# A change to a kernel

A Trainium2 kernel in raw Bass. Each change is traced through the code before it is run; then its result is given, and at the end why.

## The inputs

From the reference program:

~~~python
D_MODEL = 1024
BATCH = 1
SEQ = 512
DEPTH = 1
CHUNK = 128
SGU_HEADS = 8
SGU_HEAD_DIM = D_MODEL // SGU_HEADS
SGU_WIDTH = SGU_HEADS * SGU_HEAD_DIM
POOL_WINDOWS = (2, 4, 8, 16)
POOL_GROUPS = len(POOL_WINDOWS)
POOL_WIDTH = D_MODEL
POOL_GROUP_DIM = POOL_WIDTH // POOL_GROUPS
N_BRANCHES = 2
SPLIT_SGU = 2 * SGU_WIDTH
SPLIT_POOL = SPLIT_SGU + POOL_WIDTH
IN_WIDTH = SPLIT_POOL + N_BRANCHES * D_MODEL
N_EXPERTS = 16
N_EXPERT_GROUPS = 4
EXPERTS_PER_GROUP = N_EXPERTS // N_EXPERT_GROUPS
TOP_K = 2
D_EXPERT = D_MODEL // 2
N_MOD = 6
EPS = 1e-6
kernel_name = 'hybrid_sgu_pool_grouped_moe_adaln'
_drawn_inputs = setup_inputs
def setup_inputs(seed: int = 0) -> dict:
    key = jax.random.key(seed)
    ks = jax.random.split(key, 24)
    f32 = jnp.float32
    nrm = lambda k, shape, s: jax.random.normal(k, shape, f32) * s
    L, D = DEPTH, D_MODEL
    return {
        'x': nrm(ks[0], (BATCH, SEQ, D), 1.0),
        'c': nrm(ks[1], (BATCH, D), 1.0),
        'w_ada': nrm(ks[2], (L, D, N_MOD * D), 0.5 * D ** -0.5),
        'b_ada': nrm(ks[3], (L, N_MOD * D), 0.02),
        'norm_mix_g': 1.0 + nrm(ks[4], (L, D), 0.02),
        'w_in': nrm(ks[5], (L, D, IN_WIDTH), D ** -0.5),
        'v_norm_g': 1.0 + nrm(ks[6], (L, SGU_WIDTH), 0.02),
        'sgu_w': nrm(ks[7], (L, SGU_HEADS, CHUNK, CHUNK), CHUNK ** -0.5),
        'sgu_b': 1.0 + nrm(ks[8], (L, SGU_HEADS, CHUNK), 0.1),
        'pool_w': nrm(ks[9], (L, POOL_GROUPS, POOL_GROUP_DIM, POOL_GROUP_DIM), POOL_GROUP_DIM ** -0.5),
        'pool_scale': 1.0 + nrm(ks[10], (L, POOL_WIDTH), 0.1),
        'w_branch_a': nrm(ks[11], (L, SGU_WIDTH, D), SGU_WIDTH ** -0.5),
        'w_branch_b': nrm(ks[12], (L, POOL_WIDTH, D), POOL_WIDTH ** -0.5),
        'w_out': nrm(ks[13], (L, D, D), D ** -0.5),
        'norm_ffn_g': 1.0 + nrm(ks[14], (L, D), 0.02),
        'router_w': nrm(ks[15], (D, N_EXPERTS), D ** -0.5),
        'router_bias': nrm(ks[16], (N_EXPERTS,), 0.01),
        'w_exp_gate': nrm(ks[17], (L, N_EXPERTS, D, D_EXPERT), D ** -0.5),
        'w_exp_up': nrm(ks[18], (L, N_EXPERTS, D, D_EXPERT), D ** -0.5),
        'w_exp_down': nrm(ks[19], (L, N_EXPERTS, D_EXPERT, D), D_EXPERT ** -0.5),
        'final_norm_g': 1.0 + nrm(ks[20], (D,), 0.02),
    }
def setup_inputs(seed=0):
    import zlib
    import numpy as np
    out = dict(_drawn_inputs(seed))
    spreads = {}
    factors = {'norm_mix_g': 6.159,
     'v_norm_g': 17.753,
     'final_norm_g': 8.116,
     'norm_ffn_g': 8.0,
     'router_bias': 4.248}
    for name, (base, spread) in spreads.items():
        noise = np.random.default_rng([zlib.crc32(name.encode()), seed]).standard_normal(out[name].shape)
        drawn = base * np.exp(spread * noise) if base else spread * noise
        out[name] = jnp.asarray(drawn.astype(out[name].dtype))
    for name, factor in factors.items():
        out[name] = (out[name] * factor).astype(out[name].dtype)
    return out
~~~

## The kernel

This version passes the check below. Parts that the changes do not touch are left out, as marked.

~~~python
from contextlib import ExitStack
import concourse.bass as bass
from concourse import mybir
F32 = mybir.dt.float32
F32R = mybir.dt.float32r
I32 = mybir.dt.int32
ALU = mybir.AluOpType
ACT = mybir.ActivationFunctionType
AX_X = mybir.AxisListType.X
ds = bass.ds
P = 128
SEQ = 512
NT = SEQ // P
D = 1024
ND = D // P
NH = 8
E = 16
EG = 4
FE = D // 2
NF = FE // P
WINDOWS = (2, 4, 8, 16)
EPS = 1e-6
CH = 2048
CC = CH // ND
RING_A = 4
RING = 6
V0, U0, P0, G0, O0 = 0, 4, 8, 12, 28
M0 = 32
RAW_ADA = 8
RAW_V = RAW_ADA
RAW_G = RAW_V + G0
ADA_PLACE = (0, 1, 2, 3, 5, 6, 8, 9)
V_PLACE = (4, 7, 10, 11)
V_SPLIT = (0, 2, 1, 3)
RAW_O = RAW_G + 32
TILES_MAX = E + 8
LAST_BANK = 2
TAIL = 3
SKIP = 2048
LEAST = 1.1754943508222875e-38
FIN_X = (2, 4, 6, 8)
def tokens_moe_kernel(nc, A, out):
# ... lines 43 to 52 left out
    hf_dram = nc.dram_tensor("hf_rows", (SEQ, D), F32, kind="Internal").ap()
    y_dram = nc.dram_tensor("expert_rows", (2 * SEQ, D), F32, kind="Internal").ap()
# ... lines 55 to 57 left out
    with ctx:
        def sb(name, shape, dt=F32):
            return ctx.enter_context(nc.sbuf_tensor(name, shape, dt))
        def sem(name):
            return ctx.enter_context(nc.semaphore(name))
        ps = ctx.enter_context(nc.psum_tensor("ps", [P, 8, 512], F32))
        ident = sb("ident", [P, P])
        ones = sb("ones", [P, P])
        before = sb("before", [P, P])
# ... lines 67 to 69 left out
        with nc.sbuf_tensor("hT", [P, 2, ND, SEQ], F32R) as hT:
# ... lines 71 to 74 left out
        with nc.sbuf_tensor("below_tail", [P, 3 * D], F32), nc.sbuf_tensor("tail_sel", [P, TAIL, SEQ], F32R) as tail_sel:
            pass
        with nc.sbuf_tensor("below_sel", [P, 3 * D], F32), nc.sbuf_tensor("sel", [P, NT, P], F32R) as sel:
            pass
        with nc.sbuf_tensor("below_first", [P, D], F32), nc.sbuf_tensor("first_lo", [P, ND, P], F32R) as first_lo:
            pass
        work = sb("work", [P, 5 * D])
        mx = sb("mx", [P, NT * D])
        with nc.sbuf_tensor("first_hi", [P, ND, P], F32R) as first_hi:
# ... lines 84 to 168 left out
        sel_ready, idx_mm, idx_ready, gathered, hg_t, hg_hi, hg_lo = map(
            sem, ("sel_ready", "idx_mm", "idx_ready", "gathered", "hg_t", "hg_hi", "hg_lo"))
        silu_ready, a_ready, a_trans, aT_hi, aT_lo, y_ready, dest_ready, scattered = map(
            sem, ("silu_ready", "a_ready", "a_trans", "aT_hi", "aT_lo", "y_ready", "dest_ready", "scattered"))
        gfin_in, fin_x, fin_sq, fin_gain, fin_rms_ready, fin_ready, fin_scaled, out_done = map(
            sem, ("gfin_in", "fin_x", "fin_sq", "fin_gain", "fin_rms_ready", "fin_ready", "fin_scaled", "out_done"))
# ... lines 175 to 188 left out
        def small(n):
            at[0] += n
            return rt[:, at[0] - n:at[0]]
# ... lines 192 to 204 left out
        def mix_hi(act, activation, i):
            for j in range(2):
                m = 2 * (3 - i) + j
                act.wait_ge(mix_mm, 2 * i + j + 1)
                activation(yb[:, 0, m, :], ps[:, 2 * i + j, :], ACT.Copy,
                           scale=cols[:, 24 + m:25 + m]).then_inc(yb_hi, 1)
        def mix_lo(dve, V, i):
            for j in range(2):
                m = 2 * (3 - i) + j
                dve.wait_ge(yb_hi, 2 * i + j + 1)
                V.scalar_tensor_tensor(out=yb[:, 1, m, :], in0=ps[:, 2 * i + j, :], scalar=cols[:, 24 + m:25 + m],
                                       in1=yb[:, 0, m, :].bitcast(F32), op0=ALU.mult,
                                       op1=ALU.subtract).then_inc(yb_lo, 1)
        def turned(act, activation, t):
            for half in range(2):
                act.wait_ge(hf_t, 2 * t + half + 1)
                if t >= 2:
                    act.wait_ge(logits_mm, t - 1)
                activation(hfT[:, t % 2, 4 * half:4 * half + 4, :].rearrange("p k m -> p (k m)"),
                           ps[:, 5 * (t % 2) + half, :], ACT.Copy).then_inc(hfT_ready, 1)
        block = ctx.enter_context(nc.Block())
        def split_slot(n):
            if n == M0 - 1:
                return 4
            if n < U0:
                return V_SPLIT[n]
            return n % 2 if n < M0 else (n - M0 + 2) % RING
        def raw_place(n):
            if n < U0:
                r = V_PLACE[n]
            else:
                r = RAW_V + n if n < G0 else (RAW_O + n - O0 if n >= O0 else None)
            return r % RING_A, 16 * (r // RING_A + 1)
        def wait_reg(engine, semaphore, value, least=1):
            if not isinstance(value, int):
                value = engine.to_reg(value)
            engine.wait_ge(semaphore, least)
            engine.wait_ge(semaphore, value)
        @block.sync
        def _(sp):
            def load(slot, src, k):
                sp.dma_start(raw[:, slot, :].rearrange("p (k n) -> p k n", k=k), src).then_inc(landed[slot], 16)
# ... lines 247 to 253 left out
            def load_ada(i):
                block, kh = i // 2, i % 2
                c0 = D * (1 - block % 2) + 512 * (block // 2)
                load(ADA_PLACE[i] % RING_A, w_ada[:, 4 * kh:4 * kh + 4, c0:c0 + 512], 4)
            def load_v(n):
                half, kh = n % 2, n // 2
                load(V_PLACE[n] % RING_A, w_in[:, 4 * kh:4 * kh + 4, D + half * 512:D + half * 512 + 512], 4)
# ... lines 261 to 295 left out
            sp.dma_start(raw[:, 4, :].rearrange("p (a n) -> p a n", n=256),
                         A["pool_w"][0].rearrange("g (k p) n -> p (g k) n", p=P)).then_inc(wpool_in, 16)
            with sp.Fori(0, 4) as q:
                for j, (w, c0) in enumerate(((w_in, 3 * D), (w_a, 0), (w_in, 4 * D), (w_b, 0))):
                    wait_reg(sp, lo_ready, q * 4 + (P0 + 1 + j))
# ... lines 301 to 331 left out
            def part(i, table, chunks, source):
                new = sp.value_load(weights_of[0:1, 0, ds(table, 1)], min_val=0, max_val=1)
                again = sp.value_load(weights_of[0:1, 1, ds(table, 1)], min_val=0, max_val=1)
                with sp.If(new > 0):
                    for c in chunks:
                        wait_reg(sp, lo_ready, i * 6 + (25 + c))
                        src, k = source(c)
                        load(c, src.rearrange("a p k f -> (a p) k f"), k)
                with sp.If(again > 0):
                    for c in chunks:
                        wait_reg(sp, lo_ready, i * 6 + (25 + c))
                        sp.dma_start(signal[:, c, :], A["router_bias"]).then_inc(landed[c], 16)
            sp.wait_ge(tiles_ready, 1)
            tiles = sp.value_load(expert_of[0:1, 31:32], min_val=0, max_val=7) + E
            with sp.Fori(2, tiles) as i:
                e = sp.value_load(expert_of[0:1, ds(i, 1)], min_val=0, max_val=E - 1)
                e_prev = sp.value_load(expert_of[0:1, ds(i - 1, 1)], min_val=0, max_val=E - 1)
                part(i, i, range(4), lambda c: ((w_gate if c < 2 else w_up)[ds(e, 1), :, 4 * (c % 2):4 * (c % 2) + 4, :],
                                                4))
                part(i, i - 1, range(4, RING), lambda c: (w_down[ds(e_prev, 1), :, 2 * (c - 4):2 * (c - 4) + 2, :], 2))
            e = sp.value_load(expert_of[0:1, ds(tiles - 1, 1)], min_val=0, max_val=E - 1)
            for c in range(2):
                wait_reg(sp, lo_ready, tiles * 6 + (25 + c))
                load(c, w_down[ds(e, 1), :, 2 * c:2 * c + 2, :].rearrange("a p k f -> (a p) k f"), 2)
            wait_reg(sp, gathered, tiles * 16 + 16)
            sp.dma_start(gfin, A["final_norm_g"].partition_broadcast(P)).then_inc(gfin_in, 16)
            for i, t in enumerate((0, 1, 3)):
                sp.wait_ge(fin_ready, i + 1)
                sp.dma_start(out_rows[:, t, :], x_tiles[:, t, :]).then_inc(out_done, 16)
            sp.wait_ge(out_done, 16 * NT)
        @block.gpsimd
        def _(pool):
            g = nc.gpsimd
            g.memset(wsT, 0.0).then_inc(zero_row, 1)
            g.memset(ident[:, :], 0.0)
            g.memset(ones[:, :], 1.0)
            g.memset(before[:, :], 1.0)
            g.memset(base[:, :], 0.0)
            g.memset(eps_col[:, :], EPS)
            g.memset(half_eps[:, :], -0.5 * EPS)
            g.memset(beats[:, :, :], 1.0)
            g.iota(iota_i[:, :], pattern=[[1, P]], base=1, channel_multiplier=0)
            g.iota(tok_i[:, :], pattern=[[P, NT]], base=0, channel_multiplier=1).then_inc(pool_step, 1)
            pool.wait_ge(pool_step, 1)
            g.affine_select(out=ident[:, :], in_=ident[:, :], compare_op=ALU.not_equal, fill=1.0, base=0,
                            pattern=[[-1, P]], channel_multiplier=1).then_inc(consts, 1)
# ... lines 378 to 397 left out
            pool.dma_start(macc_b[0:1, :], A["b_ada"][:, 2 * D:6 * D]).then_inc(bb_in, 16)
            def gather(j):
                if isinstance(j, int) and j == 0:
                    pool.wait_ge(first_ready, 1)
                else:
                    wait_reg(pool, idx_ready, j + 1)
                    wait_reg(pool, hg_t, j, 0)
                g.indirect_dma_start(out=hg, out_offset=None, in_=hf_dram,
                                     in_offset=bass.IndirectOffsetOnAxis(ap=tok_idx[:, 0:1], axis=0),
                                     bounds_check=SEQ - 1, oob_is_err=False).then_inc(gathered, 16)
            def scatter(j):
                wait_reg(pool, y_ready, j + 1)
                wait_reg(pool, dest_ready, j + 1)
                g.indirect_dma_start(out=y_dram, out_offset=bass.IndirectOffsetOnAxis(ap=dest_now[:, 0:1], axis=0),
                                     in_=y, in_offset=None, bounds_check=2 * SEQ - 1,
                                     oob_is_err=False).then_inc(scattered, 16)
            for c in range(2):
                pool.wait_ge(hi_ready, M0 + c + 1)
                pool.wait_ge(lo_ready, M0 + c)
                g.tensor_tensor(wsplit[:, c + 2, 1, :], raw[:, c + 2, :], wsplit[:, c + 2, 0, :].bitcast(F32),
                                ALU.subtract).then_inc(lo_ready, 1)
            pool.wait_ge(row_ready, 4)
            for t in range(NT - 1):
                pool.wait_ge(hf_scaled, t + 1)
                g.tensor_tensor(hf[:, t, :], hf[:, t, :], shf, ALU.add).then_inc(hf_ready, 1)
            pool.wait_ge(hf_saved, 16 * NT)
            pool.wait_ge(logits_mm, NT)
            g.memset(hg, 0.0).then_inc(hg_zero, 1)
            pool.wait_ge(hg_zero, 1)
            for j in range(4):
                gather(j)
            pool.wait_ge(y_zero, 16 * NT)
            scatter(0)
            pool.wait_ge(tiles_ready, 1)
            tiles = pool.value_load(expert_of[0:1, 31:32], min_val=0, max_val=7) + E
            with pool.Fori(2, tiles - 2) as i:
                gather(i + 2)
                scatter(i - 1)
            gather(tiles)
            wait_reg(pool, gathered, tiles * 16 + 16)
            wait_reg(pool, scattered, tiles * 16 - 48)
            for t in range(NT):
                pool.dma_start(x_tiles[:, t, :], y_pairs[t][:, 0:D], accum_op=ALU.add).then_inc(y_in[t], 16)
            for t in range(NT):
                pool.wait_ge(y_in[t], 16)
                pool.dma_start(x_tiles[:, t, :], y_pairs[t][:, D:2 * D], accum_op=ALU.add).then_inc(y_in[t], 16)
            pool.wait_ge(gfin_in, 16)
            pool.wait_ge(fin_x, FIN_X[2])
            g.tensor_tensor(scaled, x_tiles[:, 2, :], gfin, ALU.mult).then_inc(fin_gain, 1)
        @block.scalar
        def _(act):
            A_ = nc.scalar.activation
            def hi(n, slot, count, used=None):
                act.wait_ge(landed[slot], count)
                if used is not None:
                    act.wait_ge(chunk_used, used)
                A_(wsplit[:, n, 0, :], raw[:, slot, :], ACT.Copy).then_inc(hi_ready, 1)
            def square_root(col, n):
                A_(root[:, 0:n], stats[:, col:col + n], ACT.Sqrt, bias=eps_col[:, 0:1],
                   scale=1.0 / D).then_inc(rooted, 1)
            def root_table(use):
                A_(root[:, NT + use:NT + use + 1], eps_col[:, :], ACT.Sqrt)
# ... lines 460 to 477 left out
            def h_affine(k):
                act.wait_ge(gain_ready, k // 4 + 1)
                x_k = ps[:, 4 + k, :] if k < 4 else xT_late[:, k - 4, :]
                A_(x_k, x_k, ACT.Identity, scale=gain[:, k:k + 1], bias=mod_cols[:, k:k + 1]).then_inc(h_aff, 1)
            def h_high(k):
                x_k = ps[:, 4 + k, :] if k < 4 else xT_late[:, k - 4, :]
                act.wait_ge(h_aff, k + 1)
                A_(hT[:, 0, k, :], x_k, ACT.Copy).then_inc(h_hi, 1)
            def h_half(k0):
                h_affine(k0)
                for k in range(k0, k0 + 4):
                    if k < k0 + 3:
                        h_affine(k + 1)
                    h_high(k)
# ... lines 492 to 545 left out
            mix_hi(act, A_, 3)
            with act.Fori(0, 4) as q:
                def hi_next(j):
                    act.wait_ge(landed[(j + 1) % 4], (q * 2 + (RAW_G // 4 + 1 + (2 if j == 3 else 0))) * 16)
                    act.wait_ge(chunk_used, q * 4 + (G0 + j))
                    A_(wsplit[:, (j + 1) % 2, 0, :], raw[:, (j + 1) % 4, :], ACT.Copy).then_inc(hi_ready, 1)
# ... lines 552 to 585 left out
            def rows_hi(j):
                act.wait_ge(hg_t, j + 1)
                A_(hgT[:, 0, :, :].rearrange("p k m -> p (k m)"), ps[:, 2:4, :].rearrange("p b n -> p (b n)"),
                   ACT.Copy).then_inc(hg_hi, 1)
            def silu(i, gate_used):
                act.wait_ge(chunk_used, gate_used)
                act.wait_ge(a_ready, i)
                A_(act_g, ps[:, 0, :], ACT.Silu).then_inc(silu_ready, 1)
            def a_hi(i):
                act.wait_ge(a_trans, i + 1)
                A_(aT[:, 0, :, :].rearrange("p k m -> p (k m)"), ps[:, 4, :], ACT.Copy).then_inc(aT_hi, 1)
            def first_rows_hi():
                for half in range(2):
                    act.wait_ge((first_t, hg_t)[half], 1)
                    A_(first_hi[:, 4 * half:4 * half + 4, :].rearrange("p k m -> p (k m)"), ps[:, 2 + half, :],
                       ACT.Copy).then_inc((first_hi_half, hg_hi)[half], 1)
            def tile(i, gate_used, second=False):
                def hi_c(c):
                    act.wait_ge(landed[c], (i + (2, 2, 3, 3, 2, 2)[c] + (13 if c < 4 else 0)) * 16)
                    act.wait_ge(chunk_used, i * 6 + (31 + c))
                    A_(wsplit[:, c, 0, :], raw[:, c, :], ACT.Copy).then_inc(hi_ready, 1)
                hi_c(0)
                hi_c(1)
                silu(i, gate_used)
                if second:
                    rows_hi(i + 1)
                hi_c(2)
                hi_c(3)
                if not second:
                    rows_hi(i + 1)
                hi_c(4)
                hi_c(5)
                a_hi(i)
            first_rows_hi()
            tile(0, M0 + 2, True)
            tile(1, 6 + 32)
            act.wait_ge(tiles_ready, 1)
            tiles = act.value_load(expert_of[0:1, 31:32], min_val=0, max_val=7) + E
            with act.Fori(2, tiles - 1) as i:
                tile(i, i * 6 + 32)
            def last_hi(c):
                act.wait_ge(landed[c], tiles * 16 + 14 * 16)
                act.wait_ge(chunk_used, tiles * 6 + (25 + c))
                A_(wsplit[:, c, 0, :], raw[:, c, :], ACT.Copy).then_inc(hi_ready, 1)
# ... lines 630 to 659 left out
        def _(dve):
            V = nc.vector
            steps = [0]
            def step(ins):
                steps[0] += 1
                ins.then_inc(chain, 1)
            def done():
                dve.wait_ge(chain, steps[0])
            def lo(n, slot):
                V.tensor_tensor(wsplit[:, n, 1, :], raw[:, slot, :], wsplit[:, n, 0, :].bitcast(F32),
                                ALU.subtract).then_inc(lo_ready, 1)
            def lo_n(n, slot):
                dve.wait_ge(hi_ready, n + 1)
                lo(split_slot(n), slot)
# ... lines 674 to 690 left out
            def root_inverse(col, n, count):
                m, half, z = stats[:, col:col + n], nrm[:, 0:n], nrm[:, NT:NT + n]
                step(V.tensor_scalar(half, m, -0.5 / D, -0.5 * EPS, ALU.mult, ALU.add))
                dve.wait_ge(rooted, count)
                step(V.reciprocal(z, root[:, 0:n]))
                done()
                step(V.tensor_tensor(m, z, z, ALU.mult))
                done()
                step(V.tensor_tensor(m, m, half, ALU.mult))
                done()
                step(V.scalar_tensor_tensor(out=m, in0=m, scalar=1.5, in1=z, op0=ALU.add, op1=ALU.mult))
                done()
            def root_inverse_1(t):
                m, half, z, q = stats[:, 24 + t:25 + t], nrm[:, 0:1], nrm[:, NT:NT + 1], nrm[:, 2 * NT:2 * NT + 1]
                step(V.tensor_scalar(half, m, -0.5 / D, -0.5 * EPS, ALU.mult, ALU.add))
                dve.wait_ge(rooted, 2 + t)
                step(V.reciprocal(z, root[:, t:t + 1]))
                done()
                step(V.scalar_tensor_tensor(out=q, in0=z, scalar=half, in1=z, op0=ALU.mult, op1=ALU.mult))
                done()
                step(V.scalar_tensor_tensor(out=m, in0=q, scalar=1.5, in1=z, op0=ALU.add, op1=ALU.mult))
                done()
            def ada(acc, slot, a):
                for k in range(ND):
                    ins = V.scalar_tensor_tensor(out=acc, in0=raw[:, slot, k * CC:(k + 1) * CC],
                                                 scalar=c_silu[:, k:k + 1], in1=acc, op0=ALU.mult, op1=ALU.add)
                    if k < ND - 1:
                        ins.then_inc(ada_step, 1)
                        dve.wait_ge(ada_step, a * (ND - 1) + (k + 1))
                    else:
                        ins.then_inc(ada_used, 1)
# ... lines 722 to 744 left out
            def modulation(h, bank):
                c = slice(4 * h, 4 * h + 4)
                c8 = slice(8 + 4 * h, 12 + 4 * h)
                dve.wait_ge(mod_mm, h + 1)
                step(V.tensor_tensor(mod_cols[:, c8], ps[:, bank, 0:4], cols[:, 40 + 4 * h:44 + 4 * h], ALU.add))
                step(V.tensor_tensor(mod_cols[:, c], ps[:, bank, 4:8], cols[:, 32 + 4 * h:36 + 4 * h], ALU.add))
                done()
                V.scalar_tensor_tensor(out=gain[:, c], in0=mod_cols[:, c8], scalar=1.0, in1=cols[:, c8],
                                       op0=ALU.add, op1=ALU.mult).then_inc(gain_ready, 1)
            def h_low(k):
                dve.wait_ge(h_hi, k + 1)
                V.tensor_tensor(hT[:, 1, k, :], ps[:, 4 + k, :] if k < 4 else xT_late[:, k - 4, :],
                                hT[:, 0, k, :].bitcast(F32), ALU.subtract).then_inc(h_lo, 1)
# ... lines 758 to 776 left out
            for n in range(V0, G0):
                if n >= U0 - 1:
                    lo_n(n + 1, (RAW_V + n + 1) % RING_A)
                if n == U0:
# ... lines 781 to 785 left out
                    for t in range(NT):
                        V.tensor_scalar(v[:, t * D:(t + 1) * D], v[:, t * D:(t + 1) * D], stats[:, 16 + t:17 + t],
                                        None, ALU.subtract).then_inc(v_centred, 1)
                    dve.wait_ge(v_square, NT)
                    inv_rms(20, NT)
                    for t in range(NT):
                        V.tensor_scalar(v[:, t * D:(t + 1) * D], v[:, t * D:(t + 1) * D], stats[:, 20 + t:21 + t],
                                        None, ALU.mult).then_inc(v_ready, 1)
                if n == P0:
                    dve.wait_ge(bsb_in, 16)
# ... lines 796 to 839 left out
            def merged_lo(k):
                dve.wait_ge(m_hi, k + 1)
                V.tensor_tensor(hT[:, 1, k, :], merged[:, k, :], hT[:, 0, k, :].bitcast(F32),
                                ALU.subtract).then_inc(m_lo, 1)
            def gate_round(q, last=False):
                def lo_next(j):
                    dve.wait_ge(hi_ready, q * 4 + (G0 + j + 2))
                    lo((j + 1) % 2, (j + 1) % 4)
                def ada_next(j):
                    dve.wait_ge(landed[j], (q * 2 + (RAW_G // 4 + 2)) * 16)
                    ada(macc_b[:, ds(q * (4 * CC) + j * CC, CC)], j, q * 4 + j)
# ... lines 851 to 899 left out
            def residual(t, half):
                b = 4 - 4 * half + t
                step(V.tensor_tensor(ps[:, b, :], ps[:, b, :], gm[:, half * 512:half * 512 + 512], ALU.mult))
                done()
                x_h = x_tiles[:, t, half * 512:half * 512 + 512]
                V.tensor_tensor(x_h, ps[:, b, :], x_h, ALU.add).then_inc(x2_half, 1)
            def normed(t):
                dve.wait_ge(sq2, t + 1)
                root_inverse_1(t)
                V.scalar_tensor_tensor(out=hf[:, t, :], in0=x_tiles[:, t, :], scalar=stats[:, 24 + t:25 + t],
                                       in1=gff, op0=ALU.mult, op1=ALU.mult).then_inc(hf_scaled, 1)
            lo_n(O0 + 3, 3)
            def mixed(t, half):
                if t < NT - 1:
                    dve.wait_ge(o_tile, 2 * t + half + 1)
                else:
                    dve.wait_ge(chunk_used, M0 - 1 + half)
                residual(t, half)
# ... lines 918 to 930 left out
            step(V.tensor_scalar(r_4c, tok_f[:, :], 2.0, float(-SKIP), ALU.mult, ALU.add))
            step(V.tensor_scalar(info[:, :, :, 0], tok_f[:, :].unsqueeze(2).broadcast_to([P, NT, E]), float(-SKIP), None,
                                 ALU.add))
            step(V.memset(r_m_all[:, NT * E:], 0.0))
# ... lines 935 to 954 left out
            def rank(values, n, result):
                pair = [P, n, EG, EG]
                mine = values.unsqueeze(3).broadcast_to(pair)
                other = values.unsqueeze(2).broadcast_to(pair)
                step(V.tensor_tensor(r_ge[:, 0:n], other, mine, ALU.subtract))
                done()
                step(V.tensor_tensor(r_ge[:, 0:n], r_ge[:, 0:n], beats[:, :, :].unsqueeze(1).broadcast_to(pair),
                                     ALU.is_ge))
                done()
                step(V.tensor_reduce(result, r_ge[:, 0:n], AX_X, ALU.add))
                done()
# ... lines 966 to 969 left out
            step(V.scalar_tensor_tensor(out=r_m, in0=r_top, scalar=2.0, in1=r_sel, op0=ALU.is_lt, op1=ALU.mult))
            step(V.tensor_scalar(r_top, r_top, 2.0, None, ALU.is_lt))
            done()
            step(V.tensor_reduce(r_gs, r_m.rearrange("p (g e) -> p g e", e=EG), AX_X, ALU.add))
# ... lines 974 to 1002 left out
            dve.wait_ge(first_mm, 1)
            V.tensor_scalar(tok_idx[:, :], ps[:, 7, 0:1], float(SKIP), None, ALU.add).then_inc(first_ready, 1)
            step(V.tensor_tensor(r_p3, r_p3, r_4.unsqueeze(2).broadcast_to(te), ALU.mult))
            done()
            step(V.tensor_copy(info[:, :, :, 2], r_p3))
            done()
            V.tensor_tensor(info[:, :, :, 3], r_p3, info[:, :, :, 2].bitcast(F32),
                            ALU.subtract).then_inc(weights_ready, 1)
            V.tensor_scalar(row_dest[:, 0:1], ps[:, 7, 1:2], float(SKIP), None, ALU.add)
            def select(j, e):
                dve.wait_ge(idx_mm, j)
                for t in range(NT):
                    ins = V.tensor_scalar(sel[:, t, :], iota1[:, :], base[:, ds(j, 1)], pos1[:, t, ds(e, 1)],
                                          ALU.add, ALU.is_equal)
                ins.then_inc(sel_ready, 1)
            def indices(j):
                dve.wait_ge(idx_mm, j + 1)
                dve.wait_ge(gathered, j * 16)
                V.tensor_scalar(tok_idx[:, :], ps[:, 7, 0:1], float(SKIP), None, ALU.add)
                V.tensor_reduce(row_w[:, ds(j, 1)], ps[:, 7, 2:4], AX_X, ALU.add)
                V.tensor_scalar(row_dest[:, ds(j, 1)], ps[:, 7, 1:2], float(SKIP), None,
                                ALU.add).then_inc(idx_ready, 1)
            def rows_lo(j):
                dve.wait_ge(hg_hi, j + 1)
                V.tensor_tensor(hgT[:, 1, :, :].rearrange("p k m -> p (k m)"),
                                ps[:, 2:4, :].rearrange("p b n -> p (b n)"),
                                hgT[:, 0, :, :].rearrange("p k m -> p (k m)").bitcast(F32),
                                ALU.subtract).then_inc(hg_lo, 1)
            step(V.tensor_scalar(r_x, r_cnt, float(P), None, ALU.is_gt))
            step(V.tensor_scalar(r_x2, r_cnt, float(2 * P), None, ALU.is_gt))
            step(V.tensor_scalar(r_x3, r_cnt, float(3 * P), None, ALU.is_gt))
            done()
            dve.wait_ge(idx_mm, 1)
            V.tensor_reduce(row_w[:, 0:1], ps[:, 6, 0:2], AX_X, ALU.add).then_inc(idx_ready, 1)
            select(1, 1)
            step(V.tensor_tensor(r_x, r_x, r_x2, ALU.add))
            step(V.tensor_scalar(r_x3, r_x3, 1.0, None, ALU.add))
            done()
            step(V.tensor_tensor(r_x2, r_x, r_x3, ALU.add))
            done()
            step(V.tensor_scalar(r_extra, r_x2[:, 0:1], -1.0 - E, None, ALU.add))
            done()
            step(V.memset(r_x2[:, 0:1], 1.0))
# ... lines 1046 to 1056 left out
            done()
            indices(1)
            for half in range(2):
                dve.wait_ge((first_hi_half, hg_hi)[half], 1)
# ... lines 1061 to 1063 left out
            step(V.tensor_reduce(r_first, r_le, AX_X, ALU.max))
            step(V.tensor_scalar(r_wrap, r_n, float(E), None, ALU.is_ge))
            step(V.tensor_scalar(r_i, iota1[:, 0:TILES_MAX], -1.0, None, ALU.add))
            step(V.tensor_tensor(r_extra, r_extra, r_cum[:, E - 1:E], ALU.add))
            done()
# ... lines 1069 to 1077 left out
            done()
            step(V.tensor_scalar(base[:, 2:TILES_MAX], r_i[:, 2:TILES_MAX], float(P), None, ALU.mult))
            V.tensor_copy(expert_of[:, 31:32], r_extra).then_inc(tiles_ready, 1)
            dve.wait_ge(tiles_ready, 1)
            lo_n(M0 + 3, 5)
            def hidden(i, up_used):
                dve.wait_ge(silu_ready, i + 1)
                dve.wait_ge(chunk_used, up_used)
                dve.wait_ge(a_trans, i)
                V.tensor_tensor(a_t, ps[:, 1, :], act_g, ALU.mult).then_inc(a_ready, 1)
            def a_lo(i):
                dve.wait_ge(aT_hi, i + 1)
                V.tensor_tensor(aT[:, 1, :, :].rearrange("p k m -> p (k m)"), ps[:, 4, :],
                                aT[:, 0, :, :].rearrange("p k m -> p (k m)").bitcast(F32),
                                ALU.subtract).then_inc(aT_lo, 1)
            def destination(j):
                dve.wait_ge(idx_ready, j + 1)
                dve.wait_ge(scattered, j * 16)
                V.tensor_copy(dest_now[:, :], row_dest[:, ds(j, 1)]).then_inc(dest_ready, 1)
            def results(j, used):
                dve.wait_ge(chunk_used, used)
                dve.wait_ge(idx_ready, j + 1)
                dve.wait_ge(scattered, j * 16)
                V.scalar_tensor_tensor(out=y, in0=ps[:, 5:7, :].rearrange("p b n -> p (b n)"),
                                       scalar=row_w[:, ds(j, 1)], in1=gf, op0=ALU.mult,
                                       op1=ALU.mult).then_inc(y_ready, 1)
            def tile(i, e2, up_used, prev, down_used=None):
                def lo_c(c):
                    dve.wait_ge(hi_ready, i * 6 + (37 + c))
                    lo(c, c)
                select(i + 2, e2)
                lo_c(0)
                lo_c(1)
                if not prev:
                    rows_lo(i + 1)
                lo_c(2)
                hidden(i, up_used)
                indices(i + 2)
                lo_c(3)
                if prev:
                    rows_lo(i + 1)
                lo_c(4)
                lo_c(5)
                if prev:
                    destination(i - 1)
                a_lo(i)
                if prev:
                    results(i - 1, down_used)
            def expert_ahead(i):
                return dve.value_load(expert_of[0:1, ds(i + 2, 1)], min_val=0, max_val=E - 1)
            tile(0, expert_ahead(0), M0 + 4, False)
            tile(1, expert_ahead(1), 6 + 34, True, 6 + 36)
            tiles = dve.value_load(expert_of[0:1, 31:32], min_val=0, max_val=7) + E
            with dve.Fori(2, tiles - 1) as i:
                tile(i, expert_ahead(i), i * 6 + 34, True, i * 6 + 36)
            step(V.tensor_scalar(tail_idx[:, :], row_dest[:, ds(tiles - 3, TAIL)], 1, None,
                                 ALU.logical_shift_right))
            done()
            step(V.tensor_copy(tail_tok[:, :], tail_idx[:, :]))
            done()
            dve.wait_ge(idx_mm, tiles + 1)
            for j in range(TAIL):
                for t in range(NT):
                    ins = V.tensor_scalar(tail_sel[:, j, t * P:(t + 1) * P], iota1[:, :], float(t * P - 1),
                                          tail_tok[:, j:j + 1], ALU.add, ALU.is_equal)
            ins.then_inc(tail_sel_ready, 1)
            dve.wait_ge(hi_ready, tiles * 6 + 31)
            lo(0, 0)
            hidden(tiles - 1, tiles * 6 + 28)
            dve.wait_ge(hi_ready, tiles * 6 + 32)
            lo(1, 1)
            dve.wait_ge(aT_hi, tiles)
            V.tensor_tensor(aT_last[:, 1, :, :].rearrange("p k m -> p (k m)"), ps[:, 4, :],
                            aT_last[:, 0, :, :].rearrange("p k m -> p (k m)").bitcast(F32),
                            ALU.subtract).then_inc(aT_lo, 1)
            dve.wait_ge(tail_hi, 1)
            V.tensor_tensor(y_lo[0], y, y_hi[0].bitcast(F32), ALU.subtract).then_inc(tail_lo, 1)
            dve.wait_ge(chunk_used, tiles * 6 + 30)
            y_53 = ps[:, 5:7, :].rearrange("p b n -> p (b n)")
            V.scalar_tensor_tensor(out=y_53, in0=y_53, scalar=row_w[:, ds(tiles - 2, 1)], in1=gf, op0=ALU.mult,
                                   op1=ALU.mult).then_inc(y_ready, 1)
            dve.wait_ge(tail_hi, 2)
# ... lines 1160 to 1169 left out
            def final_sum(t, half, count):
                dve.wait_ge(tail_mm, count)
                dve.wait_ge(y_in[t], 32)
                x_h = x_tiles[:, t, half * 512:half * 512 + 512]
                V.tensor_tensor(x_h, pair[t][:, half, :], x_h, ALU.add).then_inc(fin_x, 1)
# ... lines 1175 to 1189 left out
            def final_scale(t):
                V.scalar_tensor_tensor(out=x_tiles[:, t, :], in0=x_tiles[:, t, :], scalar=stats[:, 28 + t:29 + t],
                                       in1=gfin, op0=ALU.mult, op1=ALU.mult).then_inc(fin_ready, 1)
# ... lines 1193 to 1206 left out
        def _(pe):
            def three(out, w_hi, w_lo, m_hi_, m_lo_, first, last):
                nc.tensor.matmul(out, w_hi, m_hi_, start=first, stop=False)
                nc.tensor.matmul(out, w_hi, m_lo_, start=False, stop=False)
                return nc.tensor.matmul(out, w_lo, m_hi_, start=False, stop=last)
# ... lines 1212 to 1214 left out
            def mod_columns(h, bank):
                pe.wait_ge(ada_used, 4 * h + 4)
                for b in range(2):
                    for m in range(4):
                        mm = nc.tensor.matmul(ps[:, bank, 4 * b + m:4 * b + m + 1],
                                              macc_a[:, 2 * h + b, m * P:(m + 1) * P], ones[:, 0:1],
                                              start=True, stop=True)
                mm.then_inc(mod_mm, 1)
            pe.wait_ge(cols_ready, 1)
# ... lines 1224 to 1231 left out
            def wblock(s, part, k, width):
                return wsplit[:, s, part, k * width:(k + 1) * width]
# ... lines 1234 to 1246 left out
            def by_feature(s, moving, bank):
                for m in range(2):
                    for k in range(ND):
                        col = k * CC + m * P
                        w_hi, w_lo = wsplit[:, s, 0, col:col + P], wsplit[:, s, 1, col:col + P]
                        mm = three(ps[:, bank + m, :], w_hi, w_lo, moving[:, 0, k, :], moving[:, 1, k, :],
                                   k == 0, k == ND - 1)
                mm.then_inc(chunk_used, 1)
            pe.wait_ge(gain_ready, 1)
            pe.wait_ge(xT_saved, 2)
            v_chunk(0, range(NT), True)
            v_chunk(1, range(2), False)
            mod_columns(1, 7)
            v_chunk(2, range(NT), True)
            v_chunk(1, range(2, NT), True)
            v_chunk(3, range(NT), True)
            for n in range(U0, P0):
                pe.wait_ge(lo_ready, n + 1)
# ... lines 1265 to 1280 left out
            for h in range(NH):
                pe.wait_ge(u_ready, h + 1)
                for c in range(NT):
                    mm = nc.tensor.matmul(ps[:, h, c * P:(c + 1) * P], v[:, c * D + h * P:c * D + (h + 1) * P],
                                          wsT[:, h * P:(h + 1) * P], start=True, stop=True)
                mm.then_inc(s_mm, 1)
            def mix(i):
                g = 3 - i
                pe.wait_ge(pooled_ready, 2 * i + 2)
                pe.wait_ge(wpool_in, 16)
                for dj in range(2):
                    for k in range(2):
                        col = (2 * g + k) * 256 + dj * P
                        mm = nc.tensor.matmul(ps[:, 2 * i + dj, :], raw[:, 4, col:col + P], pooled[:, i % 2, k, :],
                                              start=(k == 0), stop=(k == 1))
                    mm.then_inc(mix_mm, 1)
# ... lines 1297 to 1304 left out
            pe.wait_ge(ya_lo, NH)
            with pe.Fori(0, 4) as q:
                for j in range(4):
                    pe.wait_ge(lo_ready, q * 4 + (G0 + j + 1))
                    pe.wait_ge(yb_lo, 2 * j + 2)
                    by_feature(j % 2, (hT, ya, hT, yb)[j], 2 * j)
            def row(b, bank):
                nc.tensor.matmul(ps[:, bank, :], ones[:, :], macc_b[:, b * 512:(b + 1) * 512],
                                 start=True, stop=True).then_inc(row_mm, 1)
            def out_tile(n, t):
                s, half, kh = split_slot(n), (n - O0) % 2, (n - O0) // 2
                for k in range(4):
                    kk = 4 * kh + k
                    mm = three(ps[:, 4 - 4 * half + t, :], hT[:, 0, kk, t * P:(t + 1) * P], hT[:, 1, kk, t * P:(t + 1) * P],
                               wblock(s, 0, k, 512), wblock(s, 1, k, 512), kk == 0, kk == ND - 1)
                return mm
# ... lines 1321 to 1349 left out
            def logits(t):
                for k in range(ND):
                    if k % 4 == 0:
                        pe.wait_ge(hfT_ready, 2 * t + k // 4 + 1)
                    mm = nc.tensor.matmul(ps[:, 4, t * E:(t + 1) * E], hfT[:, t % 2, k, :], router[:, k, :],
                                          start=(k == 0), stop=(k == ND - 1))
                mm.then_inc(logits_mm, 1)
            def turn_normed(t):
                pe.wait_ge(hf_ready, t + 1)
                if t < 2:
                    pe.wait_ge(x2_half, 2 * t + 4)
                else:
                    pe.wait_ge(hfT_ready, 2 * t - 2)
                for k in range(ND):
                    mm = nc.tensor.transpose(ps[:, 5 * (t % 2) + k // 4, (k % 4) * P:(k % 4 + 1) * P],
                                             hf[:, t, k * P:(k + 1) * P], ident[:, :])
                    if k % 4 == 3:
                        mm.then_inc(hf_t, 1)
# ... lines 1368 to 1374 left out
            pe.wait_ge(mask_ready, 1)
            nc.tensor.matmul(ps[:, 2, 0:(NT + 1) * E], before_r[:, :], r_mask[:, :], start=True, stop=False)
            for t in range(1, NT + 1):
                mm = nc.tensor.matmul(ps[:, 2, t * E:(NT + 1) * E], ones_r[:, :], r_mask[:, 0:(NT + 1 - t) * E],
                                      start=False, stop=(t == NT))
            mm.then_inc(pos_mm, 1)
            def index(j, e):
                pe.wait_ge(sel_ready, j + 1)
                pe.wait_ge(idx_ready, j)
                for t in range(NT):
                    mm = nc.tensor.matmul(ps[:, 7, 0:4], sel[:, t, :],
                                          info[:, t, ds(e, 1), :].rearrange("p a n -> p (a n)"),
                                          start=(t == 0), stop=(t == NT - 1))
                mm.then_inc(idx_mm, 1)
            def turn(j):
                pe.wait_ge(gathered, j * 16 + 16)
                pe.wait_ge(hg_lo, j)
                for k in range(ND):
                    mm = nc.tensor.transpose(ps[:, 2 + k // 4, (k % 4) * P:(k % 4 + 1) * P],
                                             hg[:, k * P:(k + 1) * P], ident[:, :])
                mm.then_inc(hg_t, 1)
            def gate_up(i, first_chunk, slot0, between=None):
                pe.wait_ge(hg_lo, i + 1)
                for c in range(4):
                    if c == 2 and between:
                        between()
                    pe.wait_ge(lo_ready, first_chunk + (c + 1))
                    for k in range(4):
                        kk = 4 * (c % 2) + k
                        mm = three(ps[:, c // 2, :], hgT[:, 0, kk, :], hgT[:, 1, kk, :],
                                   wblock(slot0 + c, 0, k, 512), wblock(slot0 + c, 1, k, 512), kk == 0, kk == ND - 1)
                    mm.then_inc(chunk_used, 1)
            def down(i, first_chunk, slot0=4, bank=5, between=None):
                pe.wait_ge(aT_lo, i + 1)
                if bank == 5:
                    pe.wait_ge(y_ready, i)
                for c in range(2):
                    pe.wait_ge(lo_ready, first_chunk + (c + 1))
                    for k in range(2):
                        for half in range(2):
                            w = 2 * k + half
                            mm = three(ps[:, bank + half, :], aT[:, 0, 2 * c + k, :], aT[:, 1, 2 * c + k, :],
                                       wblock(slot0 + c, 0, w, 512), wblock(slot0 + c, 1, w, 512),
                                       c == 0 and k == 0, c == 1 and k == 1)
                    mm.then_inc(chunk_used, 1)
                    if c == 0 and between:
                        between()
            def turn_hidden(i):
                pe.wait_ge(a_ready, i + 1)
                pe.wait_ge(aT_lo, i)
                for k in range(NF):
                    mm = nc.tensor.transpose(ps[:, 4, k * P:(k + 1) * P], a_t[:, k * P:(k + 1) * P], ident[:, :])
                mm.then_inc(a_trans, 1)
            def expert_ahead(i):
                return pe.value_load(expert_of[0:1, ds(i + 2, 1)], min_val=0, max_val=E - 1)
# ... lines 1430 to 1434 left out
            for t in range(NT):
                mm = nc.tensor.matmul(ps[:, 6, 0:2], sel[:, t, :], info[:, t, 0, 2:4], start=(t == 0), stop=(t == NT - 1))
            mm.then_inc(idx_mm, 1)
            index(1, 1)
            pe.wait_ge(gathered, 16)
            for k in range(ND):
                mm = nc.tensor.transpose(ps[:, 2 + k // 4, (k % 4) * P:(k % 4 + 1) * P], hg[:, k * P:(k + 1) * P],
                                         ident[:, :])
                if k == 3:
                    mm.then_inc(first_t, 1)
            mm.then_inc(hg_t, 1)
            for c in range(4):
                if c == 2:
                    turn(1)
                if c < 2:
                    pe.wait_ge((first_lo_half, hg_lo)[c], 1)
                pe.wait_ge(lo_ready, M0 + c + 1)
                for k in range(4):
                    kk = 4 * (c % 2) + k
                    mm = three(ps[:, c // 2, :], first_hi[:, kk, :], first_lo[:, kk, :],
                               wblock(2 + c, 0, k, 512), wblock(2 + c, 1, k, 512), kk == 0, kk == ND - 1)
                mm.then_inc(chunk_used, 1)
            pe.wait_ge(tiles_ready, 1)
            index(2, expert_ahead(0))
            def tile(i, e2, between=None):
                gate_up(i, i * 6 + 30, 0, between)
                index(i + 2, e2)
                turn(i + 1)
                down(i - 1, i * 6 + 34)
                turn_hidden(i)
            tile(1, expert_ahead(1), between=lambda: turn_hidden(0))
            tiles = pe.value_load(expert_of[0:1, 31:32], min_val=0, max_val=7) + E
            with pe.Fori(2, tiles - 1) as i:
                tile(i, expert_ahead(i))
            gate_up(tiles - 1, tiles * 6 + 24, 0)
            down(tiles - 2, tiles * 6 + 28, between=lambda: turn_hidden(tiles - 1))
            pe.wait_ge(aT_lo, tiles)
            pe.wait_ge(lo_ready, tiles * 6 + 32)
            for half in range(2):
                for w in range(half, 4, 2):
                    for c in range(2):
                        k = 2 * c + w // 2
                        mm = three(ps[:, LAST_BANK + half, :], aT_last[:, 0, k, :], aT_last[:, 1, k, :],
                                   wblock(c, 0, w, 512), wblock(c, 1, w, 512), k == 0, k == NF - 1)
                mm.then_inc(chunk_used, 1)
            def tail_add(j, t, half, first, last):
                for part in range(2):
                    mm = nc.tensor.matmul(pair[t][:, half, :], tail_sel[:, j, t * P:(t + 1) * P],
                                          (y_hi, y_lo)[part][j][:, half * 512:half * 512 + 512],
                                          start=first and part == 0, stop=last and part == 1)
                return mm
            pe.wait_ge(tail_sel_ready, 1)
            pe.wait_ge(tail_lo, 2)
            pe.wait_ge(idx_ready, tiles + 1)
            for t in range(2):
                for half in range(2):
                    for j in range(2):
                        tail_add(j, t, half, j == 0, False)
            for t in range(2):
                for half in range(2):
                    pe.wait_ge(tail_lo, half + 3)
                    tail_add(2, t, half, False, True).then_inc(tail_mm, 1)
            for t in range(2, NT):
                for half in range(2):
                    for j in range(TAIL):
                        mm = tail_add(j, t, half, j == 0, j == TAIL - 1)
                    mm.then_inc(tail_mm, 1)
_INS = ["x", "c", "w_ada", "b_ada", "norm_mix_g", "w_in", "v_norm_g", "sgu_w", "sgu_b", "pool_w", "pool_scale",
        "w_branch_a", "w_branch_b", "w_out", "norm_ffn_g", "router_w", "router_bias",
        "w_exp_gate", "w_exp_up", "w_exp_down", "final_norm_g"]
def kernel(**inputs):
    import numpy as _np
    import concourse.bacc as _bacc
    from concourse import mybir as _mybir
    from concourse.bass_utils import run_bass_kernel_spmd as _run
    nc = _bacc.Bacc("TRN2", target_bir_lowering=False, num_devices=1)
    arrays, aps = {}, {}
    for name in _INS:
        a = _np.ascontiguousarray(inputs[name])
        arrays[f"in_{name}"] = a
        aps[name] = nc.dram_tensor(f"in_{name}", a.shape, _mybir.dt.from_np(a.dtype), kind="ExternalInput").ap()
    out = nc.dram_tensor("out_0", (1, SEQ, D), F32, kind="ExternalOutput").ap()
# ... lines 1517 to 1520 left out
~~~

## The check

Each version is built for the chip and then run in the instruction-level simulator with its race detector on. The run must end, and the outputs must be finite and agree with the reference within bounds. A version can fail by a data race, a semaphore race, a deadlock, NaN or inf, wrong values, a read of memory that it has not written, or a refusal by the build. The simulator fills memory that was never written with NaN and refuses most reads of bytes that still belong to an earlier tile. The race detector takes semaphore waits and drains, with what follows from them, as order. Queue order serves between TensorE's matmuls and transposes, except in the row-tile case below; on another engine it does not order a compute instruction's write after an earlier compute instruction's read, whatever the distance. It also counts as data races, when nothing orders them, two engines on one PSUM bank and 32-partition quadrant, reads included; two matmuls from different row tiles of one tiling mode into one bank and quadrant; and two Pool instructions in which different Q7 cores both read or both write the same 16 partitions, the cores being counted from each operand's start partition. A wait on an engine's compute instruction covers its earlier compute instructions. Most reads of SBUF or PSUM bytes last written under another tensor's name are refused, padding included.

## Change 1, to the kernel above

~~~diff
--- before.py
+++ after.py
@@ -353,7 +353,7 @@
             for c in range(2):
                 wait_reg(sp, lo_ready, tiles * 6 + (25 + c))
                 load(c, w_down[ds(e, 1), :, 2 * c:2 * c + 2, :].rearrange("a p k f -> (a p) k f"), 2)
-            wait_reg(sp, gathered, tiles * 16 + 16)
+            wait_reg(sp, hg_t, tiles)
             sp.dma_start(gfin, A["final_norm_g"].partition_broadcast(P)).then_inc(gfin_in, 16)
             for i, t in enumerate((0, 1, 3)):
                 sp.wait_ge(fin_ready, i + 1)
@@ -433,8 +433,7 @@
             with pool.Fori(2, tiles - 2) as i:
                 gather(i + 2)
                 scatter(i - 1)
-            gather(tiles)
-            wait_reg(pool, gathered, tiles * 16 + 16)
+            wait_reg(pool, gathered, tiles * 16)
             wait_reg(pool, scattered, tiles * 16 - 48)
             for t in range(NT):
                 pool.dma_start(x_tiles[:, t, :], y_pairs[t][:, 0:D], accum_op=ALU.add).then_inc(y_in[t], 16)
@@ -1105,14 +1104,16 @@
                 def lo_c(c):
                     dve.wait_ge(hi_ready, i * 6 + (37 + c))
                     lo(c, c)
-                select(i + 2, e2)
+                if e2 is not None:
+                    select(i + 2, e2)
                 lo_c(0)
                 lo_c(1)
                 if not prev:
                     rows_lo(i + 1)
                 lo_c(2)
                 hidden(i, up_used)
-                indices(i + 2)
+                if e2 is not None:
+                    indices(i + 2)
                 lo_c(3)
                 if prev:
                     rows_lo(i + 1)
@@ -1128,14 +1129,15 @@
             tile(0, expert_ahead(0), M0 + 4, False)
             tile(1, expert_ahead(1), 6 + 34, True, 6 + 36)
             tiles = dve.value_load(expert_of[0:1, 31:32], min_val=0, max_val=7) + E
-            with dve.Fori(2, tiles - 1) as i:
+            with dve.Fori(2, tiles - 2) as i:
                 tile(i, expert_ahead(i), i * 6 + 34, True, i * 6 + 36)
+            tile(tiles - 2, None, tiles * 6 + 22, True, tiles * 6 + 24)
             step(V.tensor_scalar(tail_idx[:, :], row_dest[:, ds(tiles - 3, TAIL)], 1, None,
                                  ALU.logical_shift_right))
             done()
             step(V.tensor_copy(tail_tok[:, :], tail_idx[:, :]))
             done()
-            dve.wait_ge(idx_mm, tiles + 1)
+            dve.wait_ge(idx_mm, tiles)
             for j in range(TAIL):
                 for t in range(NT):
                     ins = V.tensor_scalar(tail_sel[:, j, t * P:(t + 1) * P], iota1[:, :], float(t * P - 1),
@@ -1458,14 +1460,16 @@
             index(2, expert_ahead(0))
             def tile(i, e2, between=None):
                 gate_up(i, i * 6 + 30, 0, between)
-                index(i + 2, e2)
+                if e2 is not None:
+                    index(i + 2, e2)
                 turn(i + 1)
                 down(i - 1, i * 6 + 34)
                 turn_hidden(i)
             tile(1, expert_ahead(1), between=lambda: turn_hidden(0))
             tiles = pe.value_load(expert_of[0:1, 31:32], min_val=0, max_val=7) + E
-            with pe.Fori(2, tiles - 1) as i:
+            with pe.Fori(2, tiles - 2) as i:
                 tile(i, expert_ahead(i))
+            tile(tiles - 2, None)
             gate_up(tiles - 1, tiles * 6 + 24, 0)
             down(tiles - 2, tiles * 6 + 28, between=lambda: turn_hidden(tiles - 1))
             pe.wait_ge(aT_lo, tiles)
@@ -1485,7 +1489,7 @@
                 return mm
             pe.wait_ge(tail_sel_ready, 1)
             pe.wait_ge(tail_lo, 2)
-            pe.wait_ge(idx_ready, tiles + 1)
+            pe.wait_ge(idx_ready, tiles)
             for t in range(2):
                 for half in range(2):
                     for j in range(2):
~~~

### Trace

1. The hunks, in order.
 - SP: the wait before the `gfin` load changes from `gathered >= tiles*16+16` to `hg_t >= tiles`.
 - Pool: `gather(tiles)` goes, and the wait after it becomes `gathered >= tiles*16`. This touches `hg`, `tok_idx` and `gathered`.
 - DVE `tile`: `select(i+2)` and `indices(i+2)` are skipped when `e2 is None`. This touches `sel`, `tok_idx`, `row_w`, `row_dest`, bank 7, `sel_ready` and `idx_ready`.
 - DVE loop: it ends one trip sooner, followed by a peeled `tile(tiles - 2, None, tiles*6+22, True, tiles*6+24)`. The wait before `tail_sel` becomes `idx_mm >= tiles`.
 - PE `tile`: `index` is skipped on `None`, the loop ends one trip sooner, and `tile(tiles - 2, None)` is peeled.
 - PE tail: `idx_ready >= tiles+1` becomes `idx_ready >= tiles`.

2. Gather counts. `tiles` runs from 16 to 23; take 16. `gather(0..3)` precede the loop. `Fori(2, 14)` gives i = 2..13, hence `gather(4)` to `gather(15)`. That is 16 gathers and `gathered` = 256 = `tiles*16`, so the Pool wait is met. `scatter(0)` and `scatter(1..12)` make 13 scatters, 208 = 16*16-48, which is unchanged. For 23, the last gather is 22 and the total is 368.

3. Index counts. PE makes one group for tile 0 that raises `idx_mm` and then `index(1)` and `index(2)`, so `idx_mm` = 3. `tile(1)` runs `index(3)`, and loop trips 2..13 run `index(4)` to `index(15)`. The total is 16 = `tiles`. DVE: `idx_ready` is 1 from the tile 0 reduce, 2 from `indices(1)`, then `tile(0)` runs `indices(2)` and `tile(1)` runs `indices(3)`. Trips 2..13 reach `indices(15)`, total 16. Both new waits, `idx_mm >= tiles` and `idx_ready >= tiles`, are met exactly. `select` and `index` stay paired: `index(15)` waits `sel_ready >= 16`, and both last run at i = 13.

4. Constants of the peeled DVE tile. The loop passes `i*6+34` and `i*6+36`. At i = tiles-2 these are `tiles*6+22` and `tiles*6+24`, as written. For 16: 118 and 120. PE `tile(14)` uses chunks in `gate_up` up to 14*6+34 = 118, then `down(13)` up to 120. These agree. ACT's `Fori(2, tiles-1)` still runs i up to 14, so `rows_hi(15)` and `hi_c` for tile 14 exist.

5. Does the last tile still get its rows? PE `tile(14)` calls `turn(15)`: it waits `gathered >= 256`, met by `gather(15)`, and `hg_lo >= 15`, met by `rows_lo(14)`. `hg_t` then becomes 16. `rows_hi(15)` waits `hg_t >= 16` and `rows_lo(15)` waits `hg_hi >= 16`, then `gate_up(15)` waits `hg_lo >= 16`. The removed group for tile 16 fed no later `gate_up`, since the last is `gate_up(tiles - 1)`.

6. Is there a new cycle? `gather(15)` waits `idx_ready >= 16`, which is `indices(15)` in DVE `tile(13)`, and `hg_t >= 15`, which is `turn(14)` in PE `tile(13)`. Neither needs anything from `tile(14)` of DVE, PE or ACT. SP's new wait needs `turn(15)`. That needs `gate_up(14)`, whose weights are loaded inside SP's loop before this point. The two `w_down` loads ahead of it stay as they were. No printed wait asks for more than the new totals. The waits in ACT lines 630 to 659 and DVE lines 1160 to 1169 are left out.

7. Can `gfin` land on `hg` while something uses it? The address map is left out, so suppose that they share bytes. The last writer of `hg` is `gather(15)`, whose full count `turn(15)` waited for. The last reader is `turn(15)` itself, whose last transpose raises `hg_t` to 16. TensorE completes in program order, so the increment covers all eight transposes. The old wait depended on the same `hg_t` through `gather(tiles)`.

8. Did the old SP wait also cover other work? It covered DVE through `indices(tiles)`, so also `hidden(tiles-2)`. Now `turn(15)` follows `gate_up(14)`, whose fourth chunk waits for `lo_c(3)` of DVE `tile(14)`. In the body that stands after `hidden(i, up_used)`. It also covers all of DVE `tile(13)`, `results(12)` included. The only DVE work lost is the removed `select` and `indices` themselves. This suspicion closes on `pe.wait_ge(lo_ready, first_chunk + (c + 1))`.

9. `tail_sel` over `sel`. Both were reserved 3*D above the same base, so their first 512 words coincide. Sizes are TAIL*SEQ = 1536 words against 512. The last reader of `sel` is `index(15)`, raising `idx_mm` to 16, and DVE waits for 16. What lies in the rest of the range? DVE's wait before was for PE's `index(16)`, after `gate_up(14)`. `results(13)` in `tile(14)`, in the loop before and peeled now, has waited `chunk_used >= 120`, which is `down(13)`, later in PE order than `turn(15)`. That reaches at least as far as before. No `sel` write is now pending behind it either.

10. The same-engine read of `row_dest[:, 13:16]`. DVE queue order alone does not make the read safe, and the `idx_ready >= 14` that `destination(13)` and `results(13)` wait for does not reach `indices(15)`. The write of column 15 is `indices(15)`. Formerly `indices(16)` waited `gathered >= 256`, and `gather(15)` waited `idx_ready >= 16`; that link is removed. Is another left? `rows_lo(15)` waits `hg_hi >= 16`, from `rows_hi(15)`, from `hg_t >= 16`, from `turn(15)`, from `gathered >= 256`, from `idx_ready >= 16`. The order holds before `tail_idx` is computed, and also covers `row_w` column 15.

11. Bank 7. DVE's last read before the tail sums is `indices(15)`, increment 16. PE waits `idx_ready >= tiles` before the tail sums, wherever `pair` lies. With `index(16)` gone no later matmul writes bank 7 before that. Banks 2 and 3: `aT_lo >= tiles` comes after `rows_lo(15)` on DVE. This is unchanged.

12. Pool after the change. It no longer waits `hg_t >= tiles` or `idx_ready >= tiles+1`. Next it accumulates into `x_tiles` from `y_dram`. All scatters are complete by `scattered >= 208`; `x_tiles` was read by `normed` before `hf_saved`, waited for earlier. Its second pass waits `y_in[t] >= 16`. The write to `scaled` waits `gfin_in`, hence `hg_t >= tiles`, and `fin_x >= 6`, which follows the tail sums. Closed.

13. Semaphore races. Gathers share one semaphore, but `gather(j)` waits `idx_ready >= j+1`, and `indices(j)` waited `gathered >= j*16`. So at most one is in flight at each threshold. `hg_t` is raised only by PE, in order. Operands such as `ds(tiles - 3, 1)` have the form of printed `ds(tiles - 2, 1)`, and columns stay below 24.

14. Weighing. Every count meets its new total, and the removed work was a look-ahead for a tile that never runs. The riskiest access is the DVE read of `row_dest` column `tiles-1`; `dve.wait_ge(hg_hi, j + 1)` in `rows_lo(tiles-1)` closes it. Next is the `gfin` load, closed by `hg_t >= tiles`. What remains is a wait in the unprinted lines. The forecast is a pass.

Verdict before the run: it passes the check (chance of passing: 91 in 100).

### Result

The version passed the check. It also gave the right result on a Trainium2 chip.

## Why change 1 passed

A near version failed with a data race:

~~~text
RaceCondition: Single-core race (core 0)
WRITE(work) without proper synchronization with prior op READ(work) which is PE instruction #3083, but this WRITE is only synchronized with PE instructions through #3058. The current op is SDMA packets on HWDGE queue of SP (qSPDynamicHW) engines 0,1,2,3,4,5,6,7,8,9,10,11,12,13,14,15 (#179 on engine 0).
Prior Instruction I-4255 :  PE Matmult wait:S[hg_lo]>=R[PE_tmp_4182] out=[dt.float32@ps_set+1024:[[4096, 128], [1, 128]]] in=[dt.float32@ident_set:[[128, 128], [1, 128]], dt.float32@work_set:[[5120, 128], [1, 128]]] start_tensor_calc=True stop_tensor_calc=True is_transpose=True tile_size=(128, 128) tile_position=(0, 0) 
[cut]
~~~

From that version to this one:

~~~diff
--- before.py
+++ after.py
@@ -354,5 +354,5 @@
                 wait_reg(sp, lo_ready, tiles * 6 + (25 + c))
                 load(c, w_down[ds(e, 1), :, 2 * c:2 * c + 2, :].rearrange("a p k f -> (a p) k f"), 2)
-            wait_reg(sp, gathered, tiles * 16)
+            wait_reg(sp, hg_t, tiles)
             sp.dma_start(gfin, A["final_norm_g"].partition_broadcast(P)).then_inc(gfin_in, 16)
             for i, t in enumerate((0, 1, 3)):
~~~

The easiest thing to break is the `gfin` load landing on `hg`. The near version's message puts the load's write and the transpose's read in the same tensor, `work`.

In the passing kernel, SP waited for `gathered` at `tiles * 16 + 16`. That count needed `gather(tiles)`, which itself ran `wait_reg(pool, hg_t, j, 0)` with j = `tiles`, so the load came after the last transposes. With `gather(tiles)` removed, `gathered >= tiles * 16` shows only that `gather(tiles - 1)` has landed. That gather waits for `hg_t >= tiles - 1`, so it says nothing about `turn(tiles - 1)`, which reads what it brought.

The near version waited for exactly that. Its message names a PE transpose with `wait:S[hg_lo]`, input `work_set` and output `ps_set+1024`, which is bank 2. This is likely the first transpose of `turn(tiles - 1)`. The load was ordered only through PE #3058, while the read is #3083.

`wait_reg(sp, hg_t, tiles)` keeps this version right. `turn` raises `hg_t` on its last transpose, the last count belongs to `turn(tiles - 1)`, and by the check's rule a wait on an engine's compute instruction covers its earlier compute instructions. The Trainium skill's TensorE page likewise states that matmuls complete in program order.

The trace in hindsight. The forecast was right. Step 7 decided it: `hg_t >= tiles` covers all eight transposes of the last `turn`. It rested on a supposed overlap, which the near version's message confirms.

Step 8 is partly false. "`lo_c(3)` of DVE `tile(14)`": `gate_up(14)` waits for `lo_ready` 115 to 118, and 118 comes from `lo_c(3)` of `tile(13)` (13*6+40). "It also covers all of DVE `tile(13)`, `results(12)` included" holds for the load, but not by that path: `hg_t >= tiles` alone reaches DVE only as far as `rows_lo(14)`. SP's own earlier `wait_reg(sp, lo_ready, tiles * 6 + (25 + c))` reaches 122, which is `lo_c(1)` of DVE `tile(14)` (14*6+38), after all of `tile(13)`. "The only DVE work lost" is false: `lo_c(2)` and `hidden(14)` of `tile(14)` are lost too.

The pass settles for the simulator that the lost order was not needed there, and that the left-out waits meet the new totals. The step 10 chain recounts correctly.

To carry over. To carry over, when a look-ahead DMA is removed, list the waits it made before starting; a later writer of the same buffer that waited for its completion must now be ordered after the last reader in another way, such as a wait for that reader's semaphore; here the previous DMA's count did not cover it.
